# Feed-forward down projection: more seven-product blocks in the later layers, weight sums prepared ahead through DRAM, and buffers shared by the final norm

A Trainium2 kernel in Tile, reviewed for correctness before it was run.

## The reference

~~~python
import jax, jax.numpy as jnp
from jax import lax
import numpy as np
D_MODEL = 1024
BATCH = 1
SEQ = 256
DEPTH = 2
CHUNK = 64
N_MIXERS = 2
N_CONV_LAYERS = (DEPTH + 1) // 2
N_MLA_LAYERS = DEPTH // 2
D_FF = 2816
FFN_RES_WEIGHT = 0.5
CONV_WIDTH = 31
N_HEADS = 8
QK_NOPE = 128
QK_ROPE = 64
V_HEAD = 128
Q_LORA = 512
KV_LORA = 256
ROPE_THETA = 10000.0
Q_BLOCK = 128
RMS_EPS = 1e-6
POS_OFFSET_MAX = 65536
kernel_name = "hybrid_conformer_conv_mla_macaron"
def rmsnorm(x, g):
    xf = x.astype(jnp.float32)
    y = xf * lax.rsqrt(jnp.mean(xf * xf, axis=-1, keepdims=True) + RMS_EPS) * g.astype(jnp.float32)
    return y.astype(x.dtype)
def swiglu_ffn(h, w1, w3, w2):
    return (jax.nn.silu(h @ w1) * (h @ w3)) @ w2
def conv_module(h, w_pw1, w_dw, g_norm, w_pw2):
    u = h @ w_pw1
    a, b = jnp.split(u, 2, axis=-1)
    u = a * jax.nn.sigmoid(b)
    u = lax.conv_general_dilated(
        u, w_dw[:, None, :].astype(u.dtype), window_strides=(1,),
        padding=[(CONV_WIDTH - 1, 0)],
        dimension_numbers=("NWC", "WIO", "NWC"),
        feature_group_count=D_MODEL)
    u = jax.nn.silu(rmsnorm(u, g_norm))
    return u @ w_pw2
def apply_rope(x, cos, sin):
    half = x.shape[-1] // 2
    xf = x.astype(jnp.float32)
    x1, x2 = xf[..., :half], xf[..., half:]
    out = jnp.concatenate([x1 * cos - x2 * sin, x2 * cos + x1 * sin], axis=-1)
    return out.astype(x.dtype)
def mla(h, positions, w_a, g_q, g_kv, w_uq, w_ukv, w_o):
    a = h @ w_a
    c_q = rmsnorm(a[..., :Q_LORA], g_q)
    c_kv = rmsnorm(a[..., Q_LORA:Q_LORA + KV_LORA], g_kv)
    k_rope = a[..., Q_LORA + KV_LORA:]
    q = jnp.einsum("bsc,chd->bshd", c_q, w_uq)
    q_nope, q_rope = q[..., :QK_NOPE], q[..., QK_NOPE:]
    kv = jnp.einsum("bsc,chd->bshd", c_kv, w_ukv)
    k_nope, v = kv[..., :QK_NOPE], kv[..., QK_NOPE:]
    inv_freq = ROPE_THETA ** (-2.0 * jnp.arange(QK_ROPE // 2, dtype=jnp.float32) / QK_ROPE)
    ang = positions.astype(jnp.float32)[..., None] * inv_freq
    cos, sin = jnp.cos(ang), jnp.sin(ang)
    q_rope = apply_rope(q_rope, cos[:, :, None, :], sin[:, :, None, :])
    k_rope = apply_rope(k_rope, cos, sin)
    seq = h.shape[1]
    scale = (QK_NOPE + QK_ROPE) ** -0.5
    chunk_id = jnp.arange(seq) // CHUNK
    outs = []
    for blk in range(seq // Q_BLOCK):
        q0, q1 = blk * Q_BLOCK, (blk + 1) * Q_BLOCK
        s = (jnp.einsum("bqhd,bkhd->bhqk", q_nope[:, q0:q1], k_nope[:, :q1],
                        preferred_element_type=jnp.float32)
             + jnp.einsum("bqhr,bkr->bhqk", q_rope[:, q0:q1], k_rope[:, :q1],
                          preferred_element_type=jnp.float32)) * scale
        mask = chunk_id[q0:q1, None] >= chunk_id[None, :q1]
        s = jnp.where(mask[None, None], s, -jnp.inf)
        p = jax.nn.softmax(s, axis=-1).astype(v.dtype)
        outs.append(jnp.einsum("bhqk,bkhd->bqhd", p, v[:, :q1]))
    o = jnp.concatenate(outs, axis=1)
    return o.reshape(o.shape[0], seq, N_HEADS * V_HEAD) @ w_o
def setup_inputs(seed: int = 0) -> dict:
    key = jax.random.key(seed)
    ks = jax.random.split(key, 24)
    f32 = jnp.float32
    def w(k, shape, fan_in):
        return jax.random.normal(k, shape, f32) * (fan_in ** -0.5)
    def gain(k, shape):
        return 1.0 + 0.02 * jax.random.normal(k, shape, f32)
    x = jax.random.normal(ks[0], (BATCH, SEQ, D_MODEL), f32)
    offset = jax.random.randint(ks[1], (BATCH, 1), 0, POS_OFFSET_MAX, dtype=jnp.int32)
    positions = offset + jnp.arange(SEQ, dtype=jnp.int32)[None, :]
    return {
        "x": x,
        "positions": positions,
        "ffn_norm1": gain(ks[2], (DEPTH, D_MODEL)),
        "ffn1_w1": w(ks[3], (DEPTH, D_MODEL, D_FF), D_MODEL),
        "ffn1_w3": w(ks[4], (DEPTH, D_MODEL, D_FF), D_MODEL),
        "ffn1_w2": w(ks[5], (DEPTH, D_FF, D_MODEL), D_FF),
        "mix_norm": gain(ks[6], (DEPTH, D_MODEL)),
        "ffn_norm2": gain(ks[7], (DEPTH, D_MODEL)),
        "ffn2_w1": w(ks[8], (DEPTH, D_MODEL, D_FF), D_MODEL),
        "ffn2_w3": w(ks[9], (DEPTH, D_MODEL, D_FF), D_MODEL),
        "ffn2_w2": w(ks[10], (DEPTH, D_FF, D_MODEL), D_FF),
        "conv_w_pw1": w(ks[11], (N_CONV_LAYERS, D_MODEL, 2 * D_MODEL), D_MODEL),
        "conv_w_dw": w(ks[12], (N_CONV_LAYERS, CONV_WIDTH, D_MODEL), CONV_WIDTH),
        "conv_norm": gain(ks[13], (N_CONV_LAYERS, D_MODEL)),
        "conv_w_pw2": w(ks[14], (N_CONV_LAYERS, D_MODEL, D_MODEL), D_MODEL),
        "mla_w_a": w(ks[15], (N_MLA_LAYERS, D_MODEL, Q_LORA + KV_LORA + QK_ROPE), D_MODEL),
        "mla_q_norm": gain(ks[16], (N_MLA_LAYERS, Q_LORA)),
        "mla_kv_norm": gain(ks[17], (N_MLA_LAYERS, KV_LORA)),
        "mla_w_uq": w(ks[18], (N_MLA_LAYERS, Q_LORA, N_HEADS, QK_NOPE + QK_ROPE), Q_LORA),
        "mla_w_ukv": w(ks[19], (N_MLA_LAYERS, KV_LORA, N_HEADS, QK_NOPE + V_HEAD), KV_LORA),
        "mla_w_o": w(ks[20], (N_MLA_LAYERS, N_HEADS * V_HEAD, D_MODEL), N_HEADS * V_HEAD),
        "final_norm": gain(ks[21], (D_MODEL,)),
    }
def reference(x, positions, ffn_norm1, ffn1_w1, ffn1_w3, ffn1_w2, mix_norm, ffn_norm2,
              ffn2_w1, ffn2_w3, ffn2_w2, conv_w_pw1, conv_w_dw, conv_norm, conv_w_pw2,
              mla_w_a, mla_q_norm, mla_kv_norm, mla_w_uq, mla_w_ukv, mla_w_o, final_norm):
    h = x
    for i in range(DEPTH):
        h = h + FFN_RES_WEIGHT * swiglu_ffn(rmsnorm(h, ffn_norm1[i]), ffn1_w1[i], ffn1_w3[i], ffn1_w2[i])
        m = rmsnorm(h, mix_norm[i])
        j = i // N_MIXERS
        if i % N_MIXERS == 0:
            h = h + conv_module(m, conv_w_pw1[j], conv_w_dw[j], conv_norm[j], conv_w_pw2[j])
        else:
            h = h + mla(m, positions, mla_w_a[j], mla_q_norm[j], mla_kv_norm[j],
                        mla_w_uq[j], mla_w_ukv[j], mla_w_o[j])
        h = h + FFN_RES_WEIGHT * swiglu_ffn(rmsnorm(h, ffn_norm2[i]), ffn2_w1[i], ffn2_w3[i], ffn2_w2[i])
    return rmsnorm(h, final_norm)
_drawn_inputs = setup_inputs
def setup_inputs(seed=0):
    import zlib
    import numpy as np
    out = dict(_drawn_inputs(seed))
    spreads = {}
    factors = {'ffn_norm1': 4.755,
     'mix_norm': 4.206,
     'ffn_norm2': 5.764,
     'conv_norm': 3.963,
     'mla_q_norm': 8.0,
     'mla_kv_norm': 8.0,
     'final_norm': 2.762}
    for name, (base, spread) in spreads.items():
        noise = np.random.default_rng([zlib.crc32(name.encode()), seed]).standard_normal(out[name].shape)
        drawn = base * np.exp(spread * noise) if base else spread * noise
        out[name] = __import__('jax').numpy.asarray(drawn.astype(out[name].dtype))
    for name, factor in factors.items():
        out[name] = (out[name] * factor).astype(out[name].dtype)
    return out
~~~

## The kernel before

This version passed the check below.

Parts that the change does not touch are left out, as marked.

~~~python
import math
from contextlib import ExitStack
import numpy as np
import concourse.bass as bass
import concourse.tile as tile
from concourse import mybir
from concourse.masks import make_identity
from concourse._compat import with_exitstack
F32 = mybir.dt.float32
F32R = mybir.dt.float32r
BF16 = mybir.dt.bfloat16
I32 = mybir.dt.int32
AF = mybir.ActivationFunctionType
ALU = mybir.AluOpType
AX = mybir.AxisListType
P = 128
D = 1024
S = 256
NT = S // P
KT = D // P
DFF = 2816
NF = DFF // P
HB = 2048
CHUNK = 64
TAPS = 31
PAD = TAPS - 1
H = 8
NOPE = 128
ROPE = 64
VH = 128
QL = 512
KVL = 256
THETA = 10000.0
EPS = 1e-6
RAW_BUFS = 4
W_BUFS = 4
WARM = 23
PIECES = 2
BEHIND = 6
FAST = (0, 2, 4, 6, 8)
CONV_DVE = ((0, 0, 31, 0), (0, 0, 31, 1), (2, 0, 31, 2), (4, 0, 31, 2), (5, 0, 31, 2), (7, 0, 9, 0), (7, 0, 31, 1))
CONV_POOL = ((1, 0, 31, 0), (1, 0, 31, 1), (3, 0, 31, 2), (6, 0, 23, 0), (6, 0, 23, 1))
CONV_PE = ((6, 23, 31, 0), (7, 9, 31, 0), (6, 23, 31, 1))
CONV_AMONG = ((1, 5), (3, 8), (5, 10), (7, 12))
CONV_TOTALS = (8, 16, 24, 30, 31, 32)
CONV_BEHIND = 4
CONV_FIRST = (0, 1)
CONV_LAST = (6, 7)
CONV_ORDER = (0, 2, 1, 4, 3, 5, 6, 7)
CONV_PLAIN = 4
SCALE = float((NOPE + ROPE) ** -0.5)
GCOL = {}
# ... lines 53 to 57 left out
NG = _n
def _parts(x, n, bits):
    out = []
    for _ in range(n):
        e = math.frexp(x)[1] - bits
        p = math.floor(x * 2.0 ** -e) * 2.0 ** e
        out.append(p)
        x -= p
    return out + [x]
@with_exitstack
def trunk(ctx: ExitStack, tc: tile.TileContext, x, xt, pos, invf, gains, gfin, wdw,
          f1w13, f1w2, f2w13, f2w2, cw1, cw2, wa, wuq, wukv, wo, out):
    nc = tc.nc
    const = ctx.enter_context(tc.tile_pool(name="const", bufs=1))
    rawp = ctx.enter_context(tc.tile_pool(name="raw", bufs=RAW_BUFS))
    wp = ctx.enter_context(tc.tile_pool(name="w", bufs=W_BUFS))
    xp = ctx.enter_context(tc.tile_pool(name="x", bufs=1))
    tmp = ctx.enter_context(tc.tile_pool(name="tmp", bufs=2))
    small = ctx.enter_context(tc.tile_pool(name="small", bufs=4))
    dram = ctx.enter_context(tc.tile_pool(name="dram", bufs=1, space=bass.MemoryType.DRAM))
    ps = ctx.enter_context(tc.tile_pool(name="ps", bufs=1, space=bass.MemoryType.PSUM))
# ... lines 79 to 82 left out
    BANKS = {"A": 4, "B": 3, "C": 1}
    def bank(tag, name):
        return ps.tile([P, 512], F32, tag=tag, name=uid(name), bufs=BANKS[tag])
    blocks = []
    conv_block = {}
    for i in range(2):
        for w13, w2 in ((f1w13, f1w2), (f2w13, f2w2)):
            for cc_ in range(5):
                for m in range(2):
                    blocks += [w13[i, m, 2 * cc_ + a_] for a_ in range(2)]
            blocks += [w13[i, a_, 10] for a_ in range(2)]
            blocks += [("fast", w2[i, a_]) if a_ in FAST else w2[i, a_] for a_ in range(NF // 2)]
            if w13 is f1w13:
                if i == 0:
                    for m in (-1, -2, 0, 1, 2, 3, 4, 5, 6, 7, -3, -4):
                        w = cw2[-m - 1] if m < 0 else cw1[m]
                        blocks += [w if -2 <= m < 0 else ("whole", w)]
                        conv_block[m] = len(blocks) - 1
                else:
                    blocks += [wa[0], wa[1], wa[2][:, :1280], wa[3][:, :1280]]
                    blocks += [wuq[2], wuq[0], wukv[0], wukv[1], wuq[1]]
                    blocks += [wo[a_] for a_ in range(H // 2)]
    loaded = []
    n_used = [0]
    ahead_of = {}
    def order(ins, first):
        tc.add_manual_dep(ins.ins, first.name, mybir.DependencyInfo(
            mybir.DependencyClass.NoSync, mybir.DependencyReason.DATA), reason="order")
    def behind(ins):
        for first in ahead_of.get(ins.ins.engine, [])[-BEHIND:]:
            order(ins, first)
    low_later = []
    def load(src, pieces=1):
        if isinstance(src, tuple) and src[0] == "fast":
            return load_fast(src[1])
        if isinstance(src, tuple):
            raw = rawp.tile([P, HB], F32, tag="raw", name=uid("raw"))
            nc.sync.dma_start(raw, src[1])
            return raw
        later = len(loaded) in (conv_block[-1], conv_block[-2])
        n = src.shape[-1]
        raw = rawp.tile([P, HB], F32, tag="raw", name=uid("raw"))
        hi = wp.tile([P, HB], F32R, tag="hi", name=uid("hi"))
        lo = wp.tile([P, HB], F32R, tag="lo", name=uid("lo"))
        if len(loaded) < 7:
            fetch(raw[:, :n], src)
        else:
            nc.sync.dma_start(raw[:, :n], src)
        for i in range(pieces):
            c = slice(i * n // pieces, (i + 1) * n // pieces)
            behind(nc.scalar.copy(hi[:, c], raw[:, c]))
            if later:
                low_later.append((lo[:, c], raw[:, c], hi[:, c].bitcast(F32)))
            else:
                behind(nc.vector.tensor_sub(lo[:, c], raw[:, c], hi[:, c].bitcast(F32)))
        return hi, lo
    def load_fast(src):
        raw = rawp.tile([P, HB], F32, tag="raw", name=uid("raw"))
        sums = rawp.tile([P, HB], F32, tag="raw", name=uid("sums"))
        nc.sync.dma_start(raw, src)
        v = raw.rearrange("p (b n) -> p b n", n=512)
        t = sums.rearrange("p (b n) -> p b n", n=512)
        behind(nc.gpsimd.tensor_tensor(t[:, 0:2, :], v[:, 0:4:3, :], v[:, 1:2, :].to_broadcast([P, 2, 512]), op=ALU.add))
        behind(nc.vector.tensor_add(t[:, 2, :], t[:, 0, :], v[:, 3, :]))
        behind(nc.vector.tensor_add(t[:, 3, :], t[:, 2, :], v[:, 2, :]))
        out = []
        for x, cols in ((raw, ((0, 512), (1024, 2048))), (sums, ((0, 1024), (1024, 2048)))):
            hi = wp.tile([P, HB], F32R, tag="hi", name=uid("hi"))
            lo = wp.tile([P, HB], F32R, tag="lo", name=uid("lo"))
            for c0, c1 in cols:
                behind(nc.scalar.copy(hi[:, c0:c1], x[:, c0:c1]))
                behind(nc.vector.tensor_sub(lo[:, c0:c1], x[:, c0:c1], hi[:, c0:c1].bitcast(F32)))
            out.append((hi, lo))
        return out
    def urgent(f):
        def g(*args, **kw):
            traced = nc.cur_bb.bb.instructions
            n = len(traced)
            with tc.high_priority():
                r = f(*args, **kw)
            last = {ins.engine: ins for ins in traced[n:]}
            for engine, ins in last.items():
                ahead_of.setdefault(engine, []).append(ins)
            return r
        return g
    def slots(b):
        return 2 if isinstance(blocks[b], tuple) and blocks[b][0] == "fast" else 1
    def load_ahead(ahead=W_BUFS - 2):
        b = n_used[0]
        while b < len(blocks) and slots(b) <= ahead:
            ahead -= slots(b)
            b += 1
        load_to(b)
    def load_to(last):
        while len(loaded) < last:
            loaded.append(load(blocks[len(loaded)], PIECES))
    def weights(n=1, more=True, ahead=W_BUFS - 2):
        out = []
        for _ in range(n):
# ... lines 182 to 184 left out
            else:
                load_ahead(0)
            out.append(loaded[n_used[0] - 1])
        return out
    G = const.tile([P, NG], F32, name="G")
    h = [const.tile([P, D], F32, name=f"h{tb}") for tb in range(NT)]
    nc.scalar.dma_start(G, gains)
    xraw = rawp.tile([P, HB], F32, tag="raw", name="xraw")
    xk = xraw.rearrange("p (k t) -> p k t", t=S)
    nc.scalar.dma_start(xk[:, 1:2], xt[:, 1:2])
    first_raw = [rawp.tile([P, HB], F32, tag="raw", name=uid("raw")) for _ in range(2)]
    first_dma = []
    def fetch(to, src):
        dma = nc.sync.dma_start(to, src)
        if first_dma:
            order(dma, first_dma[-1].ins)
        first_dma.append(dma)
    fetch(xk[:, :1], xt[:, :1])
    for k in range(KT):
        c = slice(k % 4 * 512, k % 4 * 512 + 512)
        fetch(first_raw[k // 4][:, c], blocks[k // 4][:, c])
        if k == 1:
            fetch(xk[:, 2:4], xt[:, 2:4])
        elif k == 3:
            fetch(xk[:, 4:], xt[:, 4:])
    ident = const.tile([P, P], F32, name="ident")
    make_identity(nc, ident)
    neghalf = const.tile([P, 1], F32, name="neghalf")
    nc.gpsimd.memset(neghalf, -0.5)
    nc.scalar.activation(const.tile([P, 1], F32, name="silu"), neghalf, AF.Silu)
    still = const.tile([P, 256], BF16, name="still")
    nc.vector.memset(still, 0.0)
    def keep_warm(n, tag="C", after=None):
        b = bank(tag, "warm")
        for _ in range(n):
            mm = nc.tensor.matmul(b[:, :256], still[:, :P], still, start=True, stop=True)
            if after is not None:
                order(mm, after.ins)
    keep_warm(WARM)
    def mm3(o, ah, al, bh, bl, start, stop, after=()):
        mm = nc.tensor.matmul(o, ah, bl, start=start, stop=False)
        for a in after:
            order(mm, a.ins)
        nc.tensor.matmul(o, ah, bh, start=False, stop=False)
        return nc.tensor.matmul(o, al, bh, start=False, stop=stop)
    def some(o, kinds, ah, al, bh, bl, start, stop):
        for n, kind in enumerate(kinds):
            mm = nc.tensor.matmul(o, al if kind == "x" else ah, bl if kind == "l" else bh,
                                  start=start and n == 0, stop=stop and n == len(kinds) - 1)
        return mm
    def tbs(tb):
        return slice(tb * P, (tb + 1) * P)
    def rstd(src, n, name, scale_in=1.0):
        ss = small.tile([P, 2], F32, tag="ss", name=uid("ss"))
        for i in range(2):
            squares(ss, src, n, i, scale_in)
        return power(ss, n, name)
    def squares(ss, src, n, i, scale_in=1.0):
        nh = n // 2
        junk = tmp.tile([P, 512], F32, tag="s", name=uid("junk"))
        nc.scalar.activation(junk[:, :nh], src[:, i * nh:(i + 1) * nh], AF.Square, scale=scale_in,
                             accum_out=ss[:, i:i + 1])
    raised = []
    def power(ss, n, name):
        ms = small.tile([P, 2], F32, tag="ms", name=uid("ms"))
        nc.gpsimd.tensor_tensor(ms[:, 0:1], ss[:, 0:1], ss[:, 1:2], op=ALU.add)
        nc.gpsimd.tensor_scalar(ms[:, 1:2], ms[:, 0:1], 1.0 / n, EPS, op0=ALU.mult, op1=ALU.add)
        r = small.tile([P, 1], F32, tag="r", name=uid(name))
        raised.append(nc.gpsimd.tensor_tensor(r, ms[:, 1:2], neghalf, op=ALU.pow))
        return r
    def transposed(src, q, n, after=(), turned=None):
        b = bank("B", "tp")
        for j in range(n):
# ... lines 258 to 263 left out
    @urgent
    def split_rows(src, q, n, gcol, dh, dl, tb, after=(), low_after=(), turned=None):
        b = transposed(src, q, n, after, turned)
        for j in range(n):
# ... lines 268 to 277 left out
    class Norm:
        def __init__(self, gname, half=False):
# ... lines 280 to 282 left out
            self.xh = xp.tile([P, KT, S], F32R, tag="Xh", name=uid("Xh"))
            self.xl = xp.tile([P, KT, S], F32R, tag="Xl", name=uid("Xl"))
# ... lines 285 to 292 left out
        def rms(self, tb):
            self.r[tb] = rstd(h[tb], D, "R")
            if self.half:
                r = small.tile([P, 1], F32, tag="rh", name=uid("rh"))
                nc.gpsimd.tensor_scalar(r, self.r[tb], 0.5, None, op0=ALU.mult)
                self.rh[tb] = r
        def early(self, i):
            if i == 1:
                self.part(0, 0)
# ... lines 302 to 311 left out
    def first_rows(X):
        act_last = dve_last = None
        for i in range(2):
            loaded.append((wp.tile([P, HB], F32R, tag="hi", name=uid("hi")),
                           wp.tile([P, HB], F32R, tag="lo", name=uid("lo"))))
        for k in range(KT):
            c = slice(k % 4 * 512, k % 4 * 512 + 512)
            raw = first_raw[k // 4][:, c]
            hi, lo = (w[:, c] for w in loaded[k // 4])
            g = G[:, X.col + k:X.col + k + 1]
            on_act = [nc.vector.tensor_copy(hi, raw) if k == 0 else nc.scalar.copy(hi, raw),
                      nc.scalar.activation(X.xh[:, k, :], xk[:, k, :], AF.Copy, scale=g)]
            on_dve = [nc.vector.tensor_sub(lo, raw, hi.bitcast(F32)),
                      nc.vector.scalar_tensor_tensor(X.xl[:, k, :], xk[:, k, :], g, X.xh[:, k, :].bitcast(F32),
                                                     op0=ALU.mult, op1=ALU.subtract)]
            if k == 0:
                on_dve.insert(0, on_act.pop(0))
            for ins in on_act:
                if act_last is not None:
                    order(ins, act_last.ins)
                act_last = ins
            for ins in on_dve:
                if dve_last is not None:
                    order(ins, dve_last.ins)
                dve_last = ins
    class Plain:
        def __init__(self, gname, act):
            self.col = GCOL[gname]
            self.x = xp.tile([P, KT, S], F32, tag="Xh", name=uid("Xp"))
            self.ss = [small.tile([P, 2], F32, tag="ss", name=uid("ss")) for _ in range(NT)]
            self.turned = []
            self.dg = [xp.tile([P, P], F32, tag=f"dR{tb}", name=uid("dR")) for tb in range(NT)]
        @urgent
        def half(self, tb, i):
            squares(self.ss[tb], h[tb], D, i)
            if tb == 0 and i == 1:
                nc.scalar.activation(small.tile([P, 1], F32, tag="silu", name="sigm"), self.ss[0][:, 1:], AF.Sigmoid)
# ... lines 349 to 356 left out
        def turn(self, tb, q, after=()):
            b = bank("B", "tp")
            for j in range(4):
                mm = nc.tensor.matmul(b[:, j * P:(j + 1) * P], h[tb][:, (4 * q + j) * P:(4 * q + j + 1) * P],
                                      self.dg[tb], start=True, stop=True)
                for a in after:
                    order(mm, a.ins)
                self.turned.append(mm)
            for j in range(4):
                k = 4 * q + j
# ... lines 367 to 369 left out
                else:
                    nc.vector.tensor_scalar(self.x[:, k, tbs(tb)], b[:, j * P:(j + 1) * P], g, None, op0=ALU.mult)
        def early(self, i):
            self.half(i // 2, i % 2)
            if i % 2 == 1:
                self.diagonal(i // 2)
                self.lows(PIECES)
            if i == 2:
                for q in range(2):
# ... lines 379 to 382 left out
    class Final:
        def __init__(self, act):
            self.act = act
            self.gf = act.tile([P, D], F32, tag="gf", name="gf")
            nc.sync.dma_start(self.gf, gfin.partition_broadcast(P))
            self.e = [None] * NT
            self.n = [0] * NT
            self.y = {}
        def piece(self, tb, c):
            n = c.stop - c.start
            t = self.act.tile([P, 512], F32, tag="hg", name=uid("hg"), bufs=4)
            q = small.tile([P, 1], F32, tag="fq", name=uid("fq"))
            junk = tmp.tile([P, 512], F32, tag="s", name=uid("junk"))
            nc.scalar.activation(junk[:, :n], h[tb][:, c], AF.Square, scale=D ** -0.5, accum_out=q)
            nc.vector.tensor_mul(t[:, :n], h[tb][:, c], self.gf[:, c])
            self.y.setdefault(tb, []).append((c, t))
            self.n[tb] += n
            if self.n[tb] < D:
                e = small.tile([P, 1], F32, tag="fe", name=uid("fe"))
                nc.gpsimd.tensor_scalar(e, q, EPS if self.e[tb] is None else self.e[tb], None, op0=ALU.add)
                self.e[tb] = e
                return
            r = small.tile([P, 1], F32, tag="r", name=uid("R"))
            m = small.tile([P, 1], F32, tag="ms", name=uid("ms"))
            nc.gpsimd.tensor_tensor(m, q, self.e[tb], op=ALU.add)
            nc.gpsimd.tensor_tensor(r, m, neghalf, op=ALU.pow)
            for i, (c, t) in enumerate(self.y[tb]):
# ... lines 410 to 412 left out
                else:
                    nc.vector.tensor_scalar(t, t, r, None, op0=ALU.mult)
                (nc.scalar, nc.sync, nc.sync)[i].dma_start(out[tbs(tb), c], t)
    class Rows:
        def __init__(self, zh, zl, nk, last=False, sh=None, sl=None):
            self.zh, self.zl, self.nk, self.last = zh, zl, nk, last
            self.sh, self.sl = sh, sl
            self.o = {(tb, d): bank("A", "o") for tb in range(NT) for d in range(2)}
            self.begun = set()
            self.early = max(i for i in range(nk // 2 - 2) if sh is None or i not in FAST)
        def begin(self, key):
            first = key not in self.begun
            self.begun.add(key)
            return first
        def mm(self, part, i, tb, d, o, key, f1, o0=0, o1=512, after=()):
            hi, lo = part
            for j in range(2):
                f = 2 * i + j
                c = slice(j * D + d * 512 + o0, j * D + d * 512 + o1)
                mm3(o, self.zh[:, f, tbs(tb)], self.zl[:, f, tbs(tb)], hi[:, c], lo[:, c], self.begin(key),
                    f == f1 - 1, after)
        def block(self, i):
            part, = weights(1, True, W_BUFS - 1)
            for tb in range(NT):
                for d in range(2):
                    apart = self.last and (tb, d) == (1, 1)
                    self.mm(part, i, tb, d, self.o[tb, d], (tb, d), 2 * self.early + 2 if apart else self.nk)
        def fast(self, i):
            n = FAST.index(i)
            (raw, sums), = weights()
            if n == 0:
                self.p = [bank(t, "p") for t in "BBBC"]
            z = lambda f, tb: (self.zh[:, f, tbs(tb)], self.zl[:, f, tbs(tb)])
            s = lambda j: (self.sh[:, 3 * n + j, :], self.sl[:, 3 * n + j, :])
            f = 2 * i
            for o, key, (ah, al), (hi, lo), q in (
                    (self.p[0], "p1", z(f, 0), raw, 0), (self.o[0, 0], (0, 0), z(f + 1, 0), raw, 2),
                    (self.o[0, 1], (0, 1), s(2), raw, 3), (self.p[2], "p5", z(f, 1), sums, 0),
                    (self.p[3], "q7", s(1), sums, 1), (self.p[1], "q6", s(0), sums, 2),
                    (self.o[1, 0], (1, 0), z(f + 1, 1), sums, 3)):
                c = slice(q * 512, q * 512 + 512)
                mm3(o, ah, al, hi[:, c], lo[:, c], self.begin(key), isinstance(key, str) and i == FAST[-1])
            if i == FAST[-1]:
                self.fold()
        def fold(self):
            p1, q6, p5, q7 = self.p
            left, right = slice(0, 512), slice(512, D)
            s1, w, z = (tmp.tile([P, 512], F32, tag="s", name=uid("fold")) for _ in range(3))
            v, y = (tmp.tile([P, 512], F32, tag="g", name=uid("fold")) for _ in range(2))
            nc.scalar.copy(s1, p1)
            nc.gpsimd.tensor_tensor(h[0][:, left], h[0][:, left], s1, op=ALU.add)
            nc.vector.tensor_sub(v, q6, s1)
            nc.vector.tensor_add(w, p5, v)
            nc.gpsimd.tensor_tensor(h[0][:, right], h[0][:, right], w, op=ALU.add)
            nc.vector.tensor_add(y, q7, v)
            nc.gpsimd.tensor_tensor(h[1][:, left], h[1][:, left], y, op=ALU.subtract)
            nc.vector.tensor_add(z, q7, w)
            nc.gpsimd.tensor_tensor(h[1][:, right], h[1][:, right], z, op=ALU.add)
        def finish(self, make_next, act):
            nb = self.nk // 2
            parts = weights(2)
            def add(tb, c, o):
                nc.vector.tensor_add(h[tb][:, c], o, h[tb][:, c])
            if self.last:
                add(1, slice(512, D), self.o[1, 1])
            nxt = None
            for i, (tb, d) in enumerate((tb, d) for tb in range(NT) for d in range(2)):
                halves = self.last and i == 3
                for o0, o1 in ((0, 256), (256, 512)) if halves else ((0, 512),):
                    o, key = (bank("B", "o")[:, :256], f"last{o0}") if halves else (self.o[tb, d], (tb, d))
                    for a, part in enumerate(parts):
                        after = nxt.turned if i == 3 and a == 1 and not self.last else ()
                        self.mm(part, nb - 2 + a, tb, d, o, key, self.nk, o0, o1, after)
                    c = slice(d * 512 + o0, d * 512 + o1)
                    urgent(add)(tb, c, o)
                    if nxt is None:
                        nxt = make_next(act)
                    if self.last:
                        nxt.piece(tb, c)
                    else:
                        nxt.early(i)
            return nxt
    def ffn(X, make_next, beside=lambda: None):
        with tc.tile_pool(name=uid("ffn"), bufs=1) as act:
            return ffn_in(act, X, make_next, beside)
    def ffn_in(act, X, make_next, beside):
        Gh = act.tile([P, NF, S], F32R, tag="Gh", name=uid("Gh"))
        Gl = act.tile([P, NF, S], F32R, tag="Gl", name=uid("Gl"))
        Sh = act.tile([P, 3 * len(FAST), P], F32R, tag="Sh", name=uid("Sh"))
        Sl = act.tile([P, 3 * len(FAST), P], F32R, tag="Sl", name=uid("Sl"))
        first = {}
        def split(dh, dl, x):
            nc.scalar.copy(dh, x)
            nc.vector.tensor_sub(dl, x, dh.bitcast(F32))
        def combine(i, b0, b1):
            n = FAST.index(i)
            sx = act.tile([P, 4, P], F32, tag="sx", name=uid("sx"))
            v = sx.rearrange("p s (i q) -> p s i q", q=32)
            sub = lambda o, a, b: nc.gpsimd.tensor_tensor(o, a, b, op=ALU.subtract)
            sub(v[:, 3], b1[:, 0], b1[:, 1])
            sub(v[:, 0], b0[:, 0], v[:, 3])
            sub(v[:, 1], b1[:, 0], b0[:, 0])
            sub(v[:, 2], b0[:, 1], v[:, 0])
            split(Sh[:, 3 * n:3 * n + 3, :], Sl[:, 3 * n:3 * n + 3, :], sx[:, :3, :])
            split(Gh[:, 2 * i, tbs(1)], Gl[:, 2 * i, tbs(1)], sx[:, 3, :])
        def turn(c, tb, w, g):
            n = w // P
            t = act.tile([P, 512], F32, tag="gt", name=uid("gt"), bufs=2)
            nc.vector.transpose(t[:, :w], g[:, :w].rearrange("p (t j q) -> p j t q", t=n, q=32))
            d = dram.tile([P, w], F32, tag="gd", name=uid("gd"), bufs=4)
            dv = d.rearrange("(j p) (i c) -> i p j c", p=32, c=32 * n)
            for i in range(4):
                nc.sync.dma_start(dv[i], t[32 * i:32 * i + 32, :w].rearrange("p (j c) -> p j c", j=4))
            b = act.tile([P, 512], F32, tag="gb", name=uid("gb"), bufs=3)
            nc.sync.dma_start(b[:, :w], d)
            bv = b[:, :w].rearrange("p (i t q) -> p t i q", i=4, q=32)
            if tb == 0:
                first[c] = bv
            t0 = 0
            if tb == 1 and 2 * c in FAST:
                t0 = 1
                combine(2 * c, first[c], bv)
            f = slice(4 * c + t0, 4 * c + n)
            gh, gl = (G_[:, f, tbs(tb)].rearrange("p t (i q) -> p t i q", q=32) for G_ in (Gh, Gl))
            split(gh, gl, bv[:, t0:])
        for c in range(6):
            both = c == 5
            w = 256 if both else 512
            kn = HB // 512
            u = {}
            for m in range(1 if both else 2):
                parts = weights(KT // kn, X.whole or c > 0 or m > 0)
                for tb in range(NT):
                    u[m, tb] = bank("A", "u")
                steps = [(k, tb) for k in range(KT) for tb in range(NT)]
                if not (X.whole and c == 0 and m == 0):
                    steps.sort(key=lambda t: (t[0] // kn, t[1]))
                if not X.whole and c == 0 and m == 0:
                    steps.sort(key=lambda t: t[1])
                if X.whole and c == 0 and m == 0:
                    steps = [(k, tb, kind) for k in range(KT) for kind in "hlx" for tb in range(NT)]
                for i, (k, tb, *kinds) in enumerate(steps):
                    hi, lo = parts[k // kn]
                    j = k % kn
                    after = X.between if X.between and c == 0 and m == 0 and i == 2 else ()
                    args = (X.xh[:, k, tbs(tb)], X.xl[:, k, tbs(tb)], hi[:, j * 512:(j + 1) * 512],
                            lo[:, j * 512:(j + 1) * 512])
                    if kinds:
                        some(u[m, tb], kinds[0], *args, (k, kinds) == (0, ["h"]), (k, kinds) == (KT - 1, ["x"]))
                    else:
                        mm3(u[m, tb], *args, k == 0, k == KT - 1, after)
                    if X.whole and c == 0 and m == 0:
                        if i == 5:
                            load_to(4)
                            for q in range(NT):
                                fetch(h[q], x[tbs(q), :])
                    if X.whole and c == 0 and m == 1 and i == KT:
                        for q in range(NT):
                            X.rms(q)
                    if c == 0 and m == 0 and i == (KT - 1 if X.between is None else 1):
                        X.late()
                        load_ahead()
                if c > 0:
                    beside()
            for tb in range(NT):
                s = tmp.tile([P, 512], F32, tag="s", name=uid("s"))
                nc.scalar.activation(s[:, :w], u[0, tb][:, :w], AF.Silu, scale=X.r[tb])
                g = tmp.tile([P, 512], F32, tag="g", name=uid("g"))
                nc.vector.scalar_tensor_tensor(g[:, :w], u[0, tb][:, w:] if both else u[1, tb], X.rh[tb], s[:, :w],
                                               op0=ALU.mult, op1=ALU.mult)
                turn(c, tb, w, g)
        o = Rows(Gh, Gl, NF, make_next is Final, Sh, Sl)
        for i in range(NF // 2 - 2):
            (o.fast if i in FAST else o.block)(i)
            beside()
        return o.finish(make_next, act)
    def conv(X, make_next):
        with tc.tile_pool(name="conv", bufs=1) as act:
            return conv_in(act, X, make_next)
    def conv_in(act, X, make_next):
        ones = const.tile([P, P], F32, name="ones")
        nc.gpsimd.memset(ones, 1.0)
        V = act.tile([P, KT, PAD + S], F32, tag="V", name="V")
        nc.gpsimd.memset(V[:, :, :PAD], 0.0)
        Y = act.tile([P, KT, S], F32, tag="Y", name="Y")
        acc = [bank(t, "acc") for t in "CB"]
        for a in acc:
            behind(nc.vector.memset(a, 0.0))
        def products(i, part, t, u):
            w = loaded[conv_block[i]]
            for k in range(KT):
                c = slice(k * 2 * P + part * P, k * 2 * P + (part + 1) * P)
                mm = nc.tensor.matmul(u[:, t], w[:, c], X.x[:, k, t], start=(k == 0), stop=(k == KT - 1))
            return mm
        @urgent
        def glu(i, t, gate, u):
            n = t.stop - t.start
            sg = tmp.tile([P, 512], F32, tag="s", name=uid("sg"))
            nc.scalar.activation(sg[:, :n], gate[:, t], AF.Sigmoid)
            nc.vector.tensor_mul(V[:, i, PAD + t.start:PAD + t.stop], u[:, t], sg[:, :n])
        every = slice(0, S)
        steps = [(i, tbs(tb)) for tb in range(NT) for i in CONV_FIRST]
        steps += [(i, every) for i in range(KT) if i not in CONV_FIRST]
        for n, (i, t) in enumerate(steps):
            load_to(conv_block[min(i + 2, KT - 1)] + 1)
# ... lines 618 to 623 left out
        silu = nc.scalar.activation(small.tile([P, 1], F32, tag="silu", name="silu2"), neghalf, AF.Silu)
        nc_silu = []
        load_to(conv_block[-4] + 1)
        n_used[0] = max(conv_block.values()) + 1
        part = {}
        odd = {}
        slot = [0]
        last_tap = [None]
        tapped = []
        def taps_dve(k, j0, j1, t, after={}):
            slot[0] ^= 1
            c = slice(slot[0] * S, slot[0] * S + t.stop - t.start)
            out = Y[:, k, t]
            for j in range(j0, j1):
# ... lines 638 to 643 left out
                if j in after:
                    order(ins, after[j].ins)
                if j > j0 and after:
                    order(ins, before.ins)
                before = ins
                tapped.append(ins)
            last_tap[0] = nc.vector.tensor_add(out, acc[(j1 - j0) % 2][:, c], out)
        last_prod = [None]
        last_sum = [None]
        later = []
        def taps_pool(k, j0, j1, t, after={}):
            if j1 - j0 < TAPS and k not in part:
                part[k] = act.tile([P, S], F32, name=uid("part"))
            if k not in odd:
                odd[k] = act.tile([P, S], F32, tag=f"odd{k % 2}", name=uid("odd"))
            y = [(part[k] if k in part else Y[:, k, :])[:, t], odd[k][:, t]]
            for j in range(j0, j1):
# ... lines 661 to 664 left out
                else:
                    p = act.tile([P, S], F32, tag="prod", name=uid("prod"), bufs=6)
# ... lines 667 to 696 left out
        def square(k, t):
            if k not in sq:
                sq[k] = act.tile([P, S], F32, tag="sq", name=uid("sq"), bufs=KT)
# ... lines 700 to 706 left out
        Z = act.tile([P, KT, S], F32, tag="Z", name="Z")
        Zh = act.tile([P, KT - CONV_PLAIN, S], F32R, tag="Zh", name="Zh")
        Zl = act.tile([P, KT - CONV_PLAIN, S], F32R, tag="Zl", name="Zl")
# ... lines 710 to 713 left out
        def normed(tb, after=()):
            ms = small.tile([P, 1], F32, tag="msc", name=uid("msc"))
            mean = nc.vector.tensor_scalar(ms, msb[tb][:, :1], 1.0 / D, EPS, op0=ALU.mult, op1=ALU.add)
            rc = small.tile([P, 1], F32, tag="rc", name=uid("rc"))
            power = nc.gpsimd.tensor_tensor(rc, ms, neghalf, op=ALU.pow)
            dg = act.tile([P, P], F32, tag="dg", name=uid("dg"), bufs=2)
# ... lines 720 to 725 left out
            for k in rows_order:
                z = act.tile([P, P], F32, tag="z", name=uid("z"), bufs=6)
# ... lines 728 to 837 left out
    def rope_tables():
        pi = const.tile([P, NT], I32, name="pi")
        fetch(pi, pos)
        fr = const.tile([P, 32], F32, name="fr")
        fetch(fr, invf)
        pf = const.tile([P, NT], F32, name="pf")
        nc.vector.tensor_copy(pf, pi)
        ang = const.tile([P, NT, 32], F32, name="ang")
# ... lines 846 to 850 left out
        k = const.tile(shape, F32, name="turns")
        nc.vector.tensor_scalar(k, a, 1.0 / (2 * math.pi), magic, op0=ALU.mult, op1=ALU.add)
        nc.vector.tensor_scalar(k, k, -magic, None, op0=ALU.add)
        kh = const.tile(shape, F32, name="turns_h")
        nc.vector.tensor_scalar(kh, k, 1.0 / 2048, magic, op0=ALU.mult, op1=ALU.add)
        nc.vector.tensor_scalar(kh, kh, -magic, 2048.0, op0=ALU.add, op1=ALU.mult)
        kl = const.tile(shape, F32, name="turns_l")
        nc.vector.tensor_sub(kl, k, kh)
        r = const.tile(shape, F32, name="red")
# ... lines 860 to 865 left out
        ra = const.tile(shape, F32, name="red_abs")
# ... lines 867 to 869 left out
        cc = const.tile([P, NT, 2, 32], F32, name="cc")
        sn = const.tile([P, NT, 2, 32], F32, name="sn")
# ... lines 872 to 878 left out
    def rope(dst, src, n, cc, sn, tb):
        w = n * 64
        t1 = tmp.tile([P, 512], F32, tag="s", name=uid("rp1"))
        t2 = tmp.tile([P, 512], F32, tag="g", name=uid("rp2"))
# ... lines 883 to 890 left out
    def mla(X, make_next, cc, sn):
        with tc.tile_pool(name="mla", bufs=1) as act:
            return mla_in(act, X, make_next, cc, sn)
    def mla_in(act, X, make_next, cc, sn):
        R = X.r
        CQ = act.tile([P, H, S], F32R, tag="CQ", name="CQ")
        CQh, CQl = CQ[:, :4, :], CQ[:, 4:, :]
        CKh = act.tile([P, 2, S], F32R, tag="CKh", name="CKh")
        CKl = act.tile([P, 2, S], F32R, tag="CKl", name="CKl")
        KR = act.tile([P, 2, S], F32, tag="KR", name="KR")
        nc.gpsimd.memset(KR, 0.0)
        mq = const.tile([P, P], BF16, name="mq")
        nc.gpsimd.memset(mq, 0.0)
        nc.gpsimd.memset(mq[0:1, :CHUNK], 1.0)
        mk = const.tile([P, CHUNK], BF16, name="mk")
# ... lines 906 to 917 left out
        def normed(u, n, tb):
            r2 = rstd(u[:, :n], n, "r2", scale_in=R[tb])
            rr = small.tile([P, 1], F32, tag="rr", name=uid("rr"))
            nc.gpsimd.tensor_tensor(rr, r2, R[tb], op=ALU.mult)
            cn = act.tile([P, n], F32, tag=f"cn{n}", name=uid("cn"), bufs=2)
            nc.vector.tensor_scalar(cn, u[:, :n], rr, None, op0=ALU.mult)
            return cn
        def key_rope(u, tb):
            kx = act.tile([P, 64], F32, tag="kx", name=uid("kx"), bufs=2)
            nc.vector.tensor_scalar(kx, u[:, KVL:KVL + ROPE], R[tb], None, op0=ALU.mult)
            kd = act.tile([P, 2, 64], F32, tag="kd", name=uid("kd"), bufs=2)
# ... lines 929 to 945 left out
        QR = act.tile([P, 4, S], F32, tag="QR", name="QR")
        KN = xp.tile([P, H, S], F32, tag="Xh", name="KN")
        QN = xp.tile([P, H, S], F32, tag="Xl", name="QN")
        VV = act.tile([P, NT, H * VH], F32, tag="VV", name="VV")
        def nope(part, dst, nk, ch, cl, width, h0, heads):
            hi, lo = part
            for i in range(heads[0], heads[1], 2):
# ... lines 953 to 961 left out
        for tb in range(NT):
# ... lines 963 to 969 left out
            q = act.tile([P, 512], F32, tag="cn512", name=uid("qrope"), bufs=2)
# ... lines 971 to 992 left out
        Oh = act.tile([P, H, S], F32R, tag="Oh", name="Oh")
        Ol = act.tile([P, H, S], F32R, tag="CQ", name="Ol")
# ... lines 995 to 1004 left out
        def softmax(sc):
            nm = small.tile([P, NT], F32, tag="nm", name=uid("nm"))
            sm = small.tile([P, NT], F32, tag="sm", name=uid("sm"))
            pr = act.tile([P, 3 * P], F32, tag="pr", name=uid("pr"), bufs=3)
# ... lines 1009 to 1019 left out
        def probs(pr):
            b = transposed(pr, 0, 3)
            pt = act.tile([P, 3 * P], F32, tag="ptT", name=uid("ptT"), bufs=2)
# ... lines 1023 to 1047 left out
    dw = const.tile([P, KT, TAPS], F32, name="dw")
# ... lines 1049 to 1051 left out
    dpool = apart.enter_context(tc.tile_pool(name="diag", bufs=1))
    def diagonals():
        fetch(dw, wdw)
        for k, j0, j1, half in CONV_PE:
# ... lines 1056 to 1058 left out
            diag[k] = dpool.tile([P, j1 - j0, P], F32, name=f"diag{k}")
# ... lines 1060 to 1062 left out
    todo = diagonals()
    def beside():
        for _ in range(4):
            next(todo, None)
    X = Norm("ffn1_0", half=True)
    first_rows(X)
    X.whole = True
    X = ffn(X, lambda act: Plain("mix_0", act), beside)
    for _ in todo:
        pass
    X = conv(X, lambda act: Norm("ffn2_0", half=True))
    apart.close()
    X = ffn(X, lambda act: Norm("ffn1_1", half=True))
    X = ffn(X, lambda act: Norm("mix_1"))
    cc, sn = rope_tables()
    X = mla(X, lambda act: Norm("ffn2_1", half=True), cc, sn)
# ... lines 1079 to 1134 left out
def build(shapes):
    import concourse.bacc as _bacc
    nc = _bacc.Bacc("TRN2", target_bir_lowering=False, num_devices=1, dynamic_dma_scratch_size=1024)
    args = [nc.dram_tensor(f"in_{n}", s, mybir.dt.from_np(np.dtype(d)), kind="ExternalInput").ap()
            for n, s, d in shapes]
    out = nc.dram_tensor("out", (S, D), F32, kind="ExternalOutput").ap()
# ... lines 1141 to 1150 left out
~~~

## The change

The first feed-forward keeps five row blocks of `w2` in the seven-product (Winograd) form, and the other three feed-forwards now use seven. For four of those seven blocks the weight sums are formed during the up projection, parked in DRAM tiles and read back, so that the down projection does not wait on the adds. Operand sums on the activation side are built for two neighbouring blocks at once. The final norm reuses existing slots (`Xl`, `gb`, `gt`) to pay for the larger operand buffers.

~~~diff
--- before.py
+++ after.py
@@ -36,9 +36,10 @@
 W_BUFS = 4
 WARM = 23
 PIECES = 2
 BEHIND = 6
-FAST = (0, 2, 4, 6, 8)
+FAST = ((0, 2, 4, 6, 8), (0, 2, 3, 4, 5, 6, 7))
+AHEAD = {3: 6, 4: 10, 6: 14, 7: 18}
 CONV_DVE = ((0, 0, 31, 0), (0, 0, 31, 1), (2, 0, 31, 2), (4, 0, 31, 2), (5, 0, 31, 2), (7, 0, 9, 0), (7, 0, 31, 1))
 CONV_POOL = ((1, 0, 31, 0), (1, 0, 31, 1), (3, 0, 31, 2), (6, 0, 23, 0), (6, 0, 23, 1))
 CONV_PE = ((6, 23, 31, 0), (7, 9, 31, 0), (6, 23, 31, 1))
 CONV_AMONG = ((1, 5), (3, 8), (5, 10), (7, 12))
@@ -84,15 +85,24 @@
     def bank(tag, name):
         return ps.tile([P, 512], F32, tag=tag, name=uid(name), bufs=BANKS[tag])
     blocks = []
     conv_block = {}
+    jobs = {}
     for i in range(2):
         for w13, w2 in ((f1w13, f1w2), (f2w13, f2w2)):
             for cc_ in range(5):
                 for m in range(2):
                     blocks += [w13[i, m, 2 * cc_ + a_] for a_ in range(2)]
             blocks += [w13[i, a_, 10] for a_ in range(2)]
-            blocks += [("fast", w2[i, a_]) if a_ in FAST else w2[i, a_] for a_ in range(NF // 2)]
+            first = len(blocks) == 22
+            for a_ in range(NF // 2):
+                w = w2[i, a_]
+                if not first and a_ in AHEAD:
+                    jobs[len(blocks) - a_ - 22 + AHEAD[a_]] = (a_, w)
+                    w = ("summed", w, a_)
+                elif a_ in FAST[0 if first else 1]:
+                    w = ("fast", w)
+                blocks.append(w)
             if w13 is f1w13:
                 if i == 0:
                     for m in (-1, -2, 0, 1, 2, 3, 4, 5, 6, 7, -3, -4):
                         w = cw2[-m - 1] if m < 0 else cw1[m]
@@ -114,8 +124,10 @@
     low_later = []
     def load(src, pieces=1):
         if isinstance(src, tuple) and src[0] == "fast":
             return load_fast(src[1])
+        if isinstance(src, tuple) and src[0] == "summed":
+            return load_summed(*src[1:])
         if isinstance(src, tuple):
             raw = rawp.tile([P, HB], F32, tag="raw", name=uid("raw"))
             nc.sync.dma_start(raw, src[1])
             return raw
@@ -142,10 +154,29 @@
         nc.sync.dma_start(raw, src)
         v = raw.rearrange("p (b n) -> p b n", n=512)
         t = sums.rearrange("p (b n) -> p b n", n=512)
         behind(nc.gpsimd.tensor_tensor(t[:, 0:2, :], v[:, 0:4:3, :], v[:, 1:2, :].to_broadcast([P, 2, 512]), op=ALU.add))
-        behind(nc.vector.tensor_add(t[:, 2, :], t[:, 0, :], v[:, 3, :]))
-        behind(nc.vector.tensor_add(t[:, 3, :], t[:, 2, :], v[:, 2, :]))
+        behind(nc.vector.tensor_add(t[:, 3, :], t[:, 0, :], v[:, 3, :]))
+        behind(nc.vector.tensor_add(t[:, 2, :], t[:, 3, :], v[:, 2, :]))
+        return split_fast(raw, sums)
+    summed = {}
+    last_turned = []
+    def sum_ahead(a, src):
+        raw = rawp.tile([P, HB], F32, tag="raw", name=uid("job"))
+        nc.sync.dma_start(raw, src)
+        v = raw.rearrange("p (b n) -> p b n", n=512)
+        for to, x, y in ((0, 0, 1), (1, 1, 3), (3, 0, 3), (2, 3, 2)):
+            behind(nc.vector.tensor_add(v[:, to, :], v[:, x, :], v[:, y, :]))
+        summed[a] = dram.tile([P, HB], F32, tag=f"summed{a}", name=uid("summed"))
+        nc.sync.dma_start(summed[a], raw)
+    def load_summed(src, a):
+        raw = rawp.tile([P, HB], F32, tag="raw", name=uid("raw"))
+        sums = rawp.tile([P, HB], F32, tag="raw", name=uid("sums"))
+        for c in (slice(0, 512), slice(1024, HB)):
+            order(nc.sync.dma_start(raw[:, c], src[:, c]), last_turned[-1].ins)
+        order(nc.sync.dma_start(sums, summed[a]), last_turned[-1].ins)
+        return split_fast(raw, sums)
+    def split_fast(raw, sums):
         out = []
         for x, cols in ((raw, ((0, 512), (1024, 2048))), (sums, ((0, 1024), (1024, 2048)))):
             hi = wp.tile([P, HB], F32R, tag="hi", name=uid("hi"))
             lo = wp.tile([P, HB], F32R, tag="lo", name=uid("lo"))
@@ -165,18 +196,21 @@
                 ahead_of.setdefault(engine, []).append(ins)
             return r
         return g
     def slots(b):
-        return 2 if isinstance(blocks[b], tuple) and blocks[b][0] == "fast" else 1
+        return 2 if isinstance(blocks[b], tuple) and blocks[b][0] in ("fast", "summed") else 1
     def load_ahead(ahead=W_BUFS - 2):
         b = n_used[0]
         while b < len(blocks) and slots(b) <= ahead:
             ahead -= slots(b)
             b += 1
         load_to(b)
     def load_to(last):
         while len(loaded) < last:
-            loaded.append(load(blocks[len(loaded)], PIECES))
+            b = len(loaded)
+            loaded.append(load(blocks[b], PIECES))
+            if b in jobs:
+                sum_ahead(*jobs[b])
     def weights(n=1, more=True, ahead=W_BUFS - 2):
         out = []
         for _ in range(n):
             n_used[0] += 1
@@ -382,16 +416,17 @@
                 self.turn(1, q, after)
     class Final:
         def __init__(self, act):
             self.act = act
-            self.gf = act.tile([P, D], F32, tag="gf", name="gf")
+            self.gf = xp.tile([P, KT, S], F32, tag="Xl", name="gf").rearrange("p k t -> p (k t)")[:, :D]
             nc.sync.dma_start(self.gf, gfin.partition_broadcast(P))
             self.e = [None] * NT
             self.n = [0] * NT
             self.y = {}
         def piece(self, tb, c):
             n = c.stop - c.start
-            t = self.act.tile([P, 512], F32, tag="hg", name=uid("hg"), bufs=4)
+            tag, bufs = (("gb", 3), ("gt", 2))[len(self.y.get(tb, ())) % 2]
+            t = self.act.tile([P, 512], F32, tag=tag, name=uid("hg"), bufs=bufs)
             q = small.tile([P, 1], F32, tag="fq", name=uid("fq"))
             junk = tmp.tile([P, 512], F32, tag="s", name=uid("junk"))
             nc.scalar.activation(junk[:, :n], h[tb][:, c], AF.Square, scale=D ** -0.5, accum_out=q)
             nc.vector.tensor_mul(t[:, :n], h[tb][:, c], self.gf[:, c])
@@ -413,14 +448,14 @@
                 else:
                     nc.vector.tensor_scalar(t, t, r, None, op0=ALU.mult)
                 (nc.scalar, nc.sync, nc.sync)[i].dma_start(out[tbs(tb), c], t)
     class Rows:
-        def __init__(self, zh, zl, nk, last=False, sh=None, sl=None):
+        def __init__(self, zh, zl, nk, last=False, sh=None, sl=None, fasts=()):
             self.zh, self.zl, self.nk, self.last = zh, zl, nk, last
-            self.sh, self.sl = sh, sl
+            self.sh, self.sl, self.fasts = sh, sl, fasts
             self.o = {(tb, d): bank("A", "o") for tb in range(NT) for d in range(2)}
             self.begun = set()
-            self.early = max(i for i in range(nk // 2 - 2) if sh is None or i not in FAST)
+            self.early = max(i for i in range(nk // 2 - 2) if i not in fasts)
         def begin(self, key):
             first = key not in self.begun
             self.begun.add(key)
             return first
@@ -437,9 +472,9 @@
                 for d in range(2):
                     apart = self.last and (tb, d) == (1, 1)
                     self.mm(part, i, tb, d, self.o[tb, d], (tb, d), 2 * self.early + 2 if apart else self.nk)
         def fast(self, i):
-            n = FAST.index(i)
+            n = self.fasts.index(i)
             (raw, sums), = weights()
             if n == 0:
                 self.p = [bank(t, "p") for t in "BBBC"]
             z = lambda f, tb: (self.zh[:, f, tbs(tb)], self.zl[:, f, tbs(tb)])
@@ -447,13 +482,13 @@
             f = 2 * i
             for o, key, (ah, al), (hi, lo), q in (
                     (self.p[0], "p1", z(f, 0), raw, 0), (self.o[0, 0], (0, 0), z(f + 1, 0), raw, 2),
                     (self.o[0, 1], (0, 1), s(2), raw, 3), (self.p[2], "p5", z(f, 1), sums, 0),
-                    (self.p[3], "q7", s(1), sums, 1), (self.p[1], "q6", s(0), sums, 2),
-                    (self.o[1, 0], (1, 0), z(f + 1, 1), sums, 3)):
+                    (self.p[3], "q7", s(1), sums, 1), (self.p[1], "q6", s(0), sums, 3),
+                    (self.o[1, 0], (1, 0), z(f + 1, 1), sums, 2)):
                 c = slice(q * 512, q * 512 + 512)
-                mm3(o, ah, al, hi[:, c], lo[:, c], self.begin(key), isinstance(key, str) and i == FAST[-1])
-            if i == FAST[-1]:
+                mm3(o, ah, al, hi[:, c], lo[:, c], self.begin(key), isinstance(key, str) and i == self.fasts[-1])
+            if i == self.fasts[-1]:
                 self.fold()
         def fold(self):
             p1, q6, p5, q7 = self.p
             left, right = slice(0, 512), slice(512, D)
@@ -493,29 +528,31 @@
                         nxt.early(i)
             return nxt
     def ffn(X, make_next, beside=lambda: None):
         with tc.tile_pool(name=uid("ffn"), bufs=1) as act:
-            return ffn_in(act, X, make_next, beside)
-    def ffn_in(act, X, make_next, beside):
+            return ffn_in(act, X, make_next, beside, FAST[0 if X.whole else 1])
+    def ffn_in(act, X, make_next, beside, fasts):
         Gh = act.tile([P, NF, S], F32R, tag="Gh", name=uid("Gh"))
         Gl = act.tile([P, NF, S], F32R, tag="Gl", name=uid("Gl"))
-        Sh = act.tile([P, 3 * len(FAST), P], F32R, tag="Sh", name=uid("Sh"))
-        Sl = act.tile([P, 3 * len(FAST), P], F32R, tag="Sl", name=uid("Sl"))
+        Sh = act.tile([P, 3 * len(fasts), P], F32R, tag="Sh", name=uid("Sh"))
+        Sl = act.tile([P, 3 * len(fasts), P], F32R, tag="Sl", name=uid("Sl"))
         first = {}
         def split(dh, dl, x):
             nc.scalar.copy(dh, x)
             nc.vector.tensor_sub(dl, x, dh.bitcast(F32))
-        def combine(i, b0, b1):
-            n = FAST.index(i)
-            sx = act.tile([P, 4, P], F32, tag="sx", name=uid("sx"))
-            v = sx.rearrange("p s (i q) -> p s i q", q=32)
+        def combine(c, count, b0, b1):
+            n = 3 * fasts.index(2 * c)
+            sx = act.tile([P, 2 if any(i % 2 for i in fasts) else 1, 4, P], F32, tag="sx", name=uid("sx"))[:, :count]
+            v = sx.rearrange("p b s (i q) -> p b s i q", q=32)
             sub = lambda o, a, b: nc.gpsimd.tensor_tensor(o, a, b, op=ALU.subtract)
-            sub(v[:, 3], b1[:, 0], b1[:, 1])
-            sub(v[:, 0], b0[:, 0], v[:, 3])
-            sub(v[:, 1], b1[:, 0], b0[:, 0])
-            sub(v[:, 2], b0[:, 1], v[:, 0])
-            split(Sh[:, 3 * n:3 * n + 3, :], Sl[:, 3 * n:3 * n + 3, :], sx[:, :3, :])
-            split(Gh[:, 2 * i, tbs(1)], Gl[:, 2 * i, tbs(1)], sx[:, 3, :])
+            even, odd = slice(0, 2 * count, 2), slice(1, 2 * count, 2)
+            sub(v[:, :, 3], b1[:, even], b1[:, odd])
+            sub(v[:, :, 0], b0[:, even], v[:, :, 3])
+            sub(v[:, :, 1], b1[:, even], b0[:, even])
+            sub(v[:, :, 2], b0[:, odd], v[:, :, 0])
+            split(*(S_[:, n:n + 3 * count, :].rearrange("p (b s) q -> p b s q", s=3) for S_ in (Sh, Sl)), sx[:, :, :3, :])
+            f = slice(4 * c, 4 * c + 2 * count, 2)
+            split(Gh[:, f, tbs(1)], Gl[:, f, tbs(1)], sx[:, :, 3, :])
         def turn(c, tb, w, g):
             n = w // P
             t = act.tile([P, 512], F32, tag="gt", name=uid("gt"), bufs=2)
             nc.vector.transpose(t[:, :w], g[:, :w].rearrange("p (t j q) -> p j t q", t=n, q=32))
@@ -523,19 +560,19 @@
             dv = d.rearrange("(j p) (i c) -> i p j c", p=32, c=32 * n)
             for i in range(4):
                 nc.sync.dma_start(dv[i], t[32 * i:32 * i + 32, :w].rearrange("p (j c) -> p j c", j=4))
             b = act.tile([P, 512], F32, tag="gb", name=uid("gb"), bufs=3)
-            nc.sync.dma_start(b[:, :w], d)
+            last_turned.append(nc.sync.dma_start(b[:, :w], d))
             bv = b[:, :w].rearrange("p (i t q) -> p t i q", i=4, q=32)
             if tb == 0:
                 first[c] = bv
-            t0 = 0
-            if tb == 1 and 2 * c in FAST:
-                t0 = 1
-                combine(2 * c, first[c], bv)
-            f = slice(4 * c + t0, 4 * c + n)
-            gh, gl = (G_[:, f, tbs(tb)].rearrange("p t (i q) -> p t i q", q=32) for G_ in (Gh, Gl))
-            split(gh, gl, bv[:, t0:])
+            own = slice(0, n)
+            if tb == 1 and 2 * c in fasts:
+                count = 2 if 2 * c + 1 in fasts else 1
+                own = slice(1, n, count)
+                combine(c, count, first[c], bv)
+            gh, gl = (G_[:, 4 * c:4 * c + n, tbs(tb)].rearrange("p t (i q) -> p t i q", q=32) for G_ in (Gh, Gl))
+            split(gh[:, own], gl[:, own], bv[:, own])
         for c in range(6):
             both = c == 5
             w = 256 if both else 512
             kn = HB // 512
@@ -580,11 +617,11 @@
                 g = tmp.tile([P, 512], F32, tag="g", name=uid("g"))
                 nc.vector.scalar_tensor_tensor(g[:, :w], u[0, tb][:, w:] if both else u[1, tb], X.rh[tb], s[:, :w],
                                                op0=ALU.mult, op1=ALU.mult)
                 turn(c, tb, w, g)
-        o = Rows(Gh, Gl, NF, make_next is Final, Sh, Sl)
+        o = Rows(Gh, Gl, NF, make_next is Final, Sh, Sl, fasts)
         for i in range(NF // 2 - 2):
-            (o.fast if i in FAST else o.block)(i)
+            (o.fast if i in fasts else o.block)(i)
             beside()
         return o.finish(make_next, act)
     def conv(X, make_next):
         with tc.tile_pool(name="conv", bufs=1) as act:
~~~

## The check

The check is the build for the chip, then a run in the instruction-level simulator with its race detector on. The run must end, and the outputs must be finite and agree with the reference within bounds. The ways it can end:

A. it passes
B. a data race: two accesses to the same memory (SBUF, PSUM or DRAM) that nothing orders, a PSUM bank conflict among them
C. a semaphore race: a wait that different increments can meet, or an increment or clear that is not ordered with a wait and can change what the wait sees
D. deadlock or hang: instructions wait on each other for ever, whether the build finds the cycle, the simulator stops, or the run times out
E. NaN or inf turns up in an output or on the way
F. wrong values: finite, but they differ from the reference by more than the check allows
G. a read of memory that was never written or still holds another tile's data, or an access out of bounds
H. the build refuses the kernel: no space, an operand or instruction that the hardware rules do not allow, or a check of the builder such as low-precision accumulation
I. the chip stops the program with an error

## The review, before the run

**Algebra of the sums.** `load_fast` now puts v0+v1+v3 in `t[:, 3]` and the full sum in `t[:, 2]`. `fast` swaps its indices to match: `q6` reads sums 3 and `o[1, 0]` reads sums 2. In `sum_ahead` the in-place order `(0,0,1), (1,1,3), (3,0,3), (2,3,2)` gives v0+v1, v1+v3, v0+v1+v3 and the full sum, in the same layout. No input is overwritten before its last use.

**Job indices.** `len(blocks) - a_ - 22 + AHEAD[a_]` is the feed-forward's start plus 6, 10, 14 or 18. All are up-projection blocks, loaded well before block 22+a. `first = len(blocks) == 22` agrees with `FAST[0 if X.whole else 1]`, because only the first `X` sets `whole`.

**DRAM tiles.** The `dram` pool has `bufs=1`. Each `summed[a]` tile is written by one DMA and read by one. Tile tracks it as it does `gd`.

**Partial load.** `load_summed` leaves `raw[:, 512:1024]` unwritten. `split_fast` copies only 0–512 and 1024–2048 of it, and the raw products use quarters 0, 2 and 3. No unwritten byte is read.

**Manual order.** `last_turned[-1]` is non-empty and was traced earlier. Both ends are sync DMAs, and the edge points backwards in the trace, so it can close a cycle only through a slot wait that points forwards.

**Weight slots (four `hi`, four `lo`).**
- `fast(i)` holds 2 and loads 2 ahead.
- `block(1)` holds 1 plus block 2's pair, and block 3 does not fit in the remaining 1.
- `fast(7)` holds 2 plus blocks 8 and 9.
- `block(8)` holds 1 plus 9, 10 and the next block.
- `finish` holds 9, 10 and two more.

Every displaced tile has its readers already traced. The raw tiles of `load_fast`, `load_summed` and the jobs are consumed where they are loaded.

**`combine`.**
- With fasts (0,2,3,4,5,6,7), c=0 has count 1, c=1..3 have count 2, and c=4 and c=5 do not enter.
- For c=1, n=3: Sh rows 3–5 serve block 2 and rows 6–8 serve block 3, matching `3 * n + j` in `fast`.
- `even` and `odd` pick t=0,2 and t=1,3. The `Gh` slice writes 4c and 4c+2, and `own = slice(1, n, count)` writes 4c+1 and 4c+3. All of `Gh` for tb=1 is covered.
- Count 1 reproduces the old code.
- Operands have three free dims, as the existing `split` of `bv` already had.

**PSUM.** The `p` banks (three B, one C) open at i=0, stop at `fasts[-1]`=7, and are then folded. `early` becomes 8, so in the last feed-forward `o[1, 1]` gets its stop at f=17, in `block(8)`, before `finish` adds it. The `halves` then take B banks that the fold has freed. For MLA's `Rows`, `fasts=()` gives the old `early`.

**Final.** `gb` receives three pieces (tb0 first, tb1 first, tb1 third) for 3 buffers, and `gt` receives two for 2. `gf` takes the `Xl` slot, whose readers are the up-projection matmuls; all are traced, so the DMA waits for their release. The slot is 2048 floats and 1024 are used.

**Space.** Sh and Sl grow by 3072 bytes each and `sx` by 2048, so 8192 per partition. The last feed-forward drops `gf` (4096) and `hg` (8192), so it shrinks. The middle ones stay below the last one's old size, after `apart.close()`. The first is unchanged.

**Numerics.** Two more blocks of eleven use the seven-product form in three feed-forwards. The sums are still fp32 and the products still three-term, so rounding error should grow only slightly.

**Least trusted.** The raw and sync-queue traffic around `sum_ahead` and `load_summed` deserves the least trust: a store waiting on Vector adds now sits among the weight loads, and the added rounding is not measured here. Every dependency found points backwards in the trace.

A 0.87, B 0.02, C 0.01, D 0.04, E 0.01, F 0.02, G 0.01, H 0.02, I 0.00

Forecast: A.

## The result

The version passed the check. It also gave the right result on a Trainium2 chip.

## Why

The check passed and a chip run gave the right result. No run with a part left out is shown, so the reasons below come from the code. The slips named are not run.

**Weight sums.** `load_fast` and `sum_ahead` must leave the same four quarters. In `load_fast`, `t[:, 3, :]` is now `t[:, 0, :]` plus v3, and `t[:, 2, :]` adds v2 to that. In `sum_ahead` the list `((0, 0, 1), (1, 1, 3), (3, 0, 3), (2, 3, 2))` works in place and ends in the same layout.

The swap of quarters 2 and 3 is what makes the in-place form possible. Writing v0+v1+v3 into quarter 2, as before, would have destroyed v2 before the full sum read it. The consumer moved too: `q6` takes `sums, 3` and `o[1, 0]` takes `sums, 2`. Changing only one side would have given finite, wrong values.

**The DRAM round trip.** `nc.sync.dma_start(summed[a], raw)` stores the sums, and `nc.sync.dma_start(sums, summed[a])` reads them back. The Trainium skill, "DMA: Bandwidth & Descriptors", states that two DMAs on one queue are not ordered for a read after a write, and that the completion semaphore is what orders them. `summed[a]` is a tile of the `dram` pool, so Tile tracks the dependency. The `order` edges to `last_turned[-1]` are `NoSync`; they place instructions but do not carry this wait. A DRAM buffer that Tile does not track would have lost it.

The next feed-forward makes a new tile for each `summed[a]`, and its store is traced after this read.

**Job positions.** When a job is recorded, `len(blocks)` is the feed-forward's start plus 22 plus `a_`. The key is therefore start plus 6, 10, 14 or 18. All four lie in the up projection, ahead of blocks 25, 26, 28 and 29, where the sums are used. During the up projection the visible look-ahead of two slots reaches at most block 22, which is a plain `("fast", w)`, so `summed[a]` and `last_turned` are set in time.

**Partly filled raw tile.** `load_summed` skips columns 512 to 1023 of `raw`. `split_fast` reads only 0–512 and 1024–2048, and `fast` uses raw quarters 0, 2 and 3. A copy of the whole tile would have read bytes that this tile never wrote.

**Paired combine.** In the seven-block set, block 2c+1 directly follows 2c whenever both are present, so `n:n + 3 * count` matches `3 * n + j` in `fast`. For count 2, `f` covers rows 4c and 4c+2 and `own = slice(1, n, count)` covers 4c+1 and 4c+3. For count 1, `own` is 1 to 3. Keeping the old start of 1 with step 1 for count 2 would have overwritten the difference in row 4c+2.

**PSUM groups.** The four `p` banks stop at `self.fasts[-1]`, which is 7 or 8, and `fold` follows. `early` becomes 8 in the later feed-forwards, so in the last one `o[1, 1]` stops at row 17, inside `block(8)`, before `finish` adds it.

**Final and space.** Three pieces go to `gb` (3 buffers) and two to `gt` (2 buffers). The growth is 3072 + 3072 + 2048 = 8192 bytes per partition. Removing `gf` and `hg` returns 12288 in the last feed-forward.

The evidence does not settle how much of the error bound the two extra seven-product blocks use. `weights` is partly left out, so the weight-slot count rests on its visible lines and the passing build.

## On a chip

The DMA skill page says queue order does not ensure that the DRAM store has landed before it is read back. The simulator's race detector, which covers DRAM, reported no unordered pair. The chip run also gave the right result, which agrees with that for the run made but would not by itself prove the order. Nothing shown says how many chip runs there were.

## The review in hindsight

The forecast of A was right. The deciding steps were the index checks: "`fast` swaps its indices to match", the statement that no input of `sum_ahead` is overwritten before its last use, and the count of `Gh` rows covered by `combine`. Each closes a silent wrong-value path with actual indices.

The unwritten quarter of `raw` was closed the same way, by comparing the columns loaded with the columns copied. The review placed the least trust in the sync-queue traffic around `sum_ahead`, and answered it with the argument that all dependencies found point backwards in the trace; the build and the run agree.

One small thinness: the DRAM hand-off is justified by "Tile tracks it as it does `gd`", without saying that the added `order` edges are `NoSync` and could not replace that wait. The conclusion stands.

## What to carry to other kernels

When a layout of precomputed operands is permuted, check every producer and every consumer index, and for an in-place sequence check that each input is read before its slot is overwritten. When data goes out to DRAM and back, find what makes the read wait for the store's completion; being on the same queue is not enough. When a tile is loaded only in part, compare the written columns with each later read.
